# A change to a kernel

A Trainium2 kernel in Tile. Each change is traced through the code before it is run; then its result is given, and at the end why.

## The inputs

From the reference program:

~~~python
D_MODEL = 2048
BATCH = 1
SEQ = 256
DEPTH = 1
GRID_W = 64
D_MIX = D_MODEL
NH_A = 4
DH_A = D_MIX // 2 // NH_A
W_A = NH_A * DH_A
NH_B = 8
DH_B = (D_MIX - W_A) // NH_B
W_B = NH_B * DH_B
CHUNK = 64
WIN_ROWS_MAX = 8
WIN_COLS = 16
D_FF = ((8 * D_MODEL // 3 + 255) // 256) * 256
CONV_W = 3
N_MOD = 6
N_GATES = 4 * NH_A
IN_SIZES = (W_A, W_A, W_A, W_A, N_GATES, W_B, W_B, W_B)
IN_COLS = sum(IN_SIZES)
IN_SPLITS = tuple(int(s) for s in np.cumsum(IN_SIZES)[:-1])
EPS = 1e-6
kernel_name = 'hybrid_mlstm_natten_convglu_adaln_block'
_drawn_inputs = setup_inputs
def setup_inputs(seed: int = 0) -> dict:
    key = jax.random.key(seed)
    ks = jax.random.split(key, 20)
    nrm = jax.random.normal
    f32 = jnp.float32
    x = nrm(ks[0], (BATCH, SEQ, D_MODEL), f32)
    c = nrm(ks[1], (BATCH, D_MODEL), f32)
    w_ada = nrm(ks[2], (DEPTH, D_MODEL, N_MOD * D_MODEL), f32) * (0.5 * D_MODEL ** -0.5)
    b_ada = nrm(ks[3], (DEPTH, N_MOD * D_MODEL), f32) * 0.02
    g_norm1 = 1.0 + 0.02 * nrm(ks[4], (DEPTH, D_MODEL), f32)
    w_in = nrm(ks[5], (DEPTH, D_MODEL, IN_COLS), f32) * D_MODEL ** -0.5
    gk = jax.random.split(ks[6], 4)
    b_gates = jnp.concatenate([
        0.1 * nrm(gk[0], (DEPTH, NH_A), f32),
        3.0 + 0.5 * nrm(gk[1], (DEPTH, NH_A), f32),
        0.1 * nrm(gk[2], (DEPTH, NH_A), f32),
        3.0 + 0.5 * nrm(gk[3], (DEPTH, NH_A), f32),
    ], axis=-1)
    g_head_a = 1.0 + 0.02 * nrm(ks[7], (DEPTH, W_A), f32)
    rpb = 0.1 * nrm(ks[8], (DEPTH, NH_B, 2 * WIN_ROWS_MAX - 1, 2 * WIN_COLS - 1), f32)
    w_out = nrm(ks[9], (DEPTH, D_MIX, D_MODEL), f32) * D_MIX ** -0.5
    g_norm2 = 1.0 + 0.02 * nrm(ks[10], (DEPTH, D_MODEL), f32)
    w_up = nrm(ks[11], (DEPTH, D_MODEL, 2 * D_FF), f32) * D_MODEL ** -0.5
    conv_w = nrm(ks[12], (DEPTH, CONV_W, D_FF), f32) * CONV_W ** -0.5
    conv_b = 0.02 * nrm(ks[13], (DEPTH, D_FF), f32)
    w_down = nrm(ks[14], (DEPTH, D_FF, D_MODEL), f32) * D_FF ** -0.5
    g_final = 1.0 + 0.02 * nrm(ks[15], (D_MODEL,), f32)
    return {'x': x, 'c': c, 'w_ada': w_ada, 'b_ada': b_ada, 'g_norm1': g_norm1, 'w_in': w_in,
            'b_gates': b_gates, 'g_head_a': g_head_a, 'rpb': rpb, 'w_out': w_out, 'g_norm2': g_norm2,
            'w_up': w_up, 'conv_w': conv_w, 'conv_b': conv_b, 'w_down': w_down, 'g_final': g_final}
def setup_inputs(seed=0):
    import zlib
    import numpy as np
    out = dict(_drawn_inputs(seed))
    spreads = {}
    factors = {'g_norm1': 8.0,
     'g_head_a': 32.517,
     'rpb': 8.0,
     'g_norm2': 8.0,
     'conv_b': 24.079,
     'g_final': 7.602}
    for name, (base, spread) in spreads.items():
        noise = np.random.default_rng([zlib.crc32(name.encode()), seed]).standard_normal(out[name].shape)
        drawn = base * np.exp(spread * noise) if base else spread * noise
        out[name] = __import__('jax').numpy.asarray(drawn.astype(out[name].dtype))
    for name, factor in factors.items():
        out[name] = (out[name] * factor).astype(out[name].dtype)
    return out
~~~

## The kernel

This version passes the check below. Parts that the changes do not touch are left out, as marked.

~~~python
from contextlib import ExitStack
import concourse.bass as bass
import concourse.tile as tile
from concourse import mybir
from concourse._compat import with_exitstack
F32 = mybir.dt.float32
F32R = mybir.dt.float32r
AF = mybir.ActivationFunctionType
ALU = mybir.AluOpType
AX = mybir.AxisListType
PSUM = bass.MemoryType.PSUM
P = 128
D = 2048
KT = D // P
S = 256
ST = S // P
NH_A = 4
DH_A = 256
NH_B = 8
DH_B = 128
GW = 64
WIN = 16
FF = 5632
FT = FF // P
# ... lines 25 to 30 stand in the diff
CHUNK_COLS = {}
for _i, _n in enumerate(("qa", "ka", "va", "oa")):
    for _h in range(2):
        CHUNK_COLS[f"{_n}{_h}"] = _i * 1024 + _h * 512
for _i, _n in enumerate(("qb", "kb", "vb")):
    for _h in range(2):
        CHUNK_COLS[f"{_n}{_h}"] = 4112 + _i * 1024 + _h * 512
GATE_COL = 4096
CHUNK_ORDER = ("oa0", "qa0", "ka0", "va0", "oa1", "qa1", "ka1", "va1", "qb0", "kb0", "vb0", "qb1", "kb1", "vb1")
SH1, SC1, GA1, SH2, SC2, GA2 = range(6)
def splits(n, step):
    return [(a, min(a + step, n)) for a in range(0, n, step)]
def group_bounds():
    out, k = [], 0
    for g in KGROUPS:
# ... lines 46 to 73 stand in the diff
    NCOL[_n] = (_at, _at + _w)
    _at += _w
NCOLS = _at
NCONST = 7 * P + GW
@with_exitstack
def block_kernel(ctx, tc, xT_d, cols_d, bg_d, rpb_d, ada_d, win_d, wg_d, wout_d, wup_d, wdown_d, const_d, sel_d, out_d):
    nc = tc.nc
    V, A, T, G = nc.vector, nc.scalar, nc.tensor, nc.gpsimd
    cpool = ctx.enter_context(tc.tile_pool(name="cpool", bufs=1))
    ring = ctx.enter_context(tc.tile_pool(name="ring", bufs=1))
    wpool = ctx.enter_context(tc.tile_pool(name="wpool", bufs=1))
    cols = cpool.tile([P, NCOLS], F32, name="cols")
    ones = cpool.tile([P, P], F32, name="ones")
    ident = cpool.tile([P, P], F32, name="ident")
    xT = cpool.tile([P, KT, S], F32, name="xT")
# ... lines 89 to 108 stand in the diff
        wh = wpool.tile([P, PIECE], F32R, name="wh", tag="wh", bufs=WH_BUFS)[:, : nk * w].rearrange("p (a b) -> p a b", a=nk)
        wl = wpool.tile([P, PIECE], F32R, name="wl", tag="wl", bufs=WL_BUFS)[:, : nk * w].rearrange("p (a b) -> p a b", a=nk)
        A.copy(wh, wr)
        V.tensor_sub(wl, wr, wh.bitcast(F32))
        return wh, wl
    def hl_tiles():
        hh = ring.tile([P, S], F32R, name="hh", tag="hh", bufs=HH_BUFS)
        hl = ring.tile([P, S], F32R, name="hl", tag="hl", bufs=HH_BUFS)
        return hh, hl
    def mm_w(acc, wh, wl, k, h, first, last, nn=4):
        for n in range(nn):
            w_h, w_l = (w[:, k, n * P : (n + 1) * P] for w in (wh, wl))
            st = first and n % 2 == 0
            T.matmul(acc[:, n, :], w_h, h[0], start=st, stop=False, skip_group_check=True)
            T.matmul(acc[:, n, :], w_h, h[1], start=False, stop=False, skip_group_check=True)
            T.matmul(acc[:, n, :], w_l, h[0], start=False, stop=last, skip_group_check=True)
    def mm_x(acc, wh, wl, k, h, first, last):
        for t in range(ST):
            h_h, h_l = (x[:, t * P : (t + 1) * P] for x in h)
            T.matmul(acc[:, t, :], h_h, wh[:, k, :], start=first, stop=False, skip_group_check=True)
            T.matmul(acc[:, t, :], h_h, wl[:, k, :], start=False, stop=False, skip_group_check=True)
            T.matmul(acc[:, t, :], h_l, wh[:, k, :], start=False, stop=last, skip_group_check=True)
    def rsqrt(pool, out, v, shape):
        y = pool.tile(shape, F32, name="rs_y", tag="t1k", bufs=t1_bufs[0])
        q = pool.tile(shape, F32, name="rs_q", tag="t1k", bufs=t1_bufs[0])
        A.activation(y, v, AF.Ln)
        A.activation(y, y, AF.Exp, scale=-0.5)
        V.tensor_mul(q, y, y)
        V.scalar_tensor_tensor(q, q, -0.5, v, ALU.mult, ALU.mult)
        V.scalar_tensor_tensor(out, q, 1.5, y, ALU.add, ALU.mult)
    def rstd_bcast(pool, out, ss):
        v = pool.tile([P, S], F32, name="rs_v", tag="t1k", bufs=t1_bufs[0])
        V.tensor_scalar(v, ss, 1.0 / D, EPS, ALU.mult, ALU.add)
        rsqrt(pool, out, v, [P, S])
    def make_h(pool, k, part, rstd, shift):
        t = pool.tile([P, S], F32, name="h_t", tag="t1k", bufs=t1_bufs[0])
        hh, hl = hl_tiles()
        V.scalar_tensor_tensor(t, xT[:, k, :], acol[:, part, k : k + 1], rstd, ALU.mult, ALU.mult)
# ... lines 147 to 186 stand in the diff
        def load(self, steps, over):
            self.run()
            self.steps, self.i, self.over, self.t = steps, 0, max(1, over), 0
        def tick(self):
            self.t += 1
            while self.i < len(self.steps) and self.i < self.t * len(self.steps) / self.over:
                self.steps[self.i]()
                self.i += 1
        def run(self):
            while self.i < len(self.steps):
                self.steps[self.i]()
# ... lines 198 to 204 stand in the diff
    accp = pstack.enter_context(tc.tile_pool(name="accp", bufs=2, space=PSUM))
    psp = pstack.enter_context(tc.tile_pool(name="psp", bufs=4, space=PSUM))
    def ps():
        return psp.tile([P, 512], F32, name="ps", tag="ps")
    maskw = ppool.tile([P, 2, 3, P], F32, name="maskw")
    nmask = ppool.tile([P, GW], F32, name="nmask")
    sel = ppool.tile([4, 4, P], F32, name="sel")
    triU = ppool.tile([P, P], F32, name="triU")
    triL = ppool.tile([P, P], F32, name="triL")
    nc.sync.dma_start(cols, cols_d)
    nc.scalar.dma_start(ident, const_d[:, 0:P])
    nc.scalar.dma_start(maskw, const_d[:, P : 7 * P].rearrange("p (d b c) -> p d b c", d=2, b=3))
    nc.scalar.dma_start(nmask, const_d[:, 7 * P : 7 * P + GW])
    nc.scalar.dma_start(sel, sel_d)
    V.memset(ones, 1.0)
    V.tensor_scalar(triU, maskw[:, 0, 0, :], 0.0, None, ALU.is_equal)
    V.tensor_scalar(triL, maskw[:, 1, 0, :], 0.0, None, ALU.is_equal)
    A.activation(small, col("c"), AF.Exp, scale=-1.0)
# ... lines 223 to 228 stand in the diff
    def sumsq_steps():
        ssb = ps()
        for k in range(KT):
            sq = apool.tile([P, S], F32, name="sq", tag="t1k", bufs=t1_bufs[0])
            A.activation(sq, xT[:, k, :], AF.Square)
# ... lines 234 to 242 stand in the diff
    nc.sync.dma_start(wg, wg_d)
    wgh = ppool.tile([P, KT, 16], F32R, name="wgh")
    wgl = ppool.tile([P, KT, 16], F32R, name="wgl")
    A.copy(wgh, wg)
    V.tensor_sub(wgl, wg, wgh.bitcast(F32))
    btab = ppool.tile([P, NH_B, 6, GW], F32, name="btab")
    def load_bias():
        rev = apool.tile([P, P], F32, name="rev", tag="t1k", bufs=t1_bufs[0])
        nc.sync.dma_start(rev, const_d[:, 7 * P + GW : 8 * P + GW])
        for h in range(NH_B):
            raw = wpool.tile([P, PIECE], F32, name="wr", tag="wr", bufs=WR_BUFS)[:, : 6 * GW]
            for rl in range(2):
                src = bass.AP(rpb_d.tensor, (h * 15 + 5 - rl) * 127, [[1, GW], [127, 6], [1, GW]])
                nc.sync.dma_start(raw[rl * GW : (rl + 1) * GW].rearrange("p (a b) -> p a b", b=GW), src)
            tp = ps()
            T.matmul(tp[:, : 6 * GW], rev, raw, start=True, stop=True)
            V.tensor_tensor(btab[:, h], tp[:, : 6 * GW].rearrange("p (a b) -> p a b", b=GW), nmask.unsqueeze(1).to_broadcast([P, 6, GW]), ALU.add)
    res = {}
    for n in ("qb", "kb", "qa", "ka", "oa"):
        res[n] = ppool.tile([P, 8, S], F32, name=f"r_{n}")
    res["vb"] = ppool.tile([P, ST, 1024], F32, name="r_vb")
    res["va"] = ppool.tile([P, ST, NH_A, DH_A + 1], F32, name="r_va")
    gat = ppool.tile([P, ST, 16], F32, name="gat")
    V.memset(res["va"][:, :, :, DH_A : DH_A + 1], 1.0)
    mix = [None] * KT
    def natten(h):
        qT, kT, vb = res["qb"], res["kb"], res["vb"]
        scp = ps()
        for t in range(ST):
            T.matmul(scp[:, t * S : (t + 1) * S], qT[:, h, t * P : (t + 1) * P], kT[:, h, :], start=True, stop=True)
        s = apool.tile([P, ST, S], F32, name="n_s", tag="t2k", bufs=2)
        mx = apool.tile([P, ST], F32, name="n_mx", tag="n_mx", bufs=2)
# ... lines 275 to 288 stand in the diff
                T.transpose(tp[:, u * S + t * P : u * S + (t + 1) * P], s[:, t, u * P : (u + 1) * P], ident)
        pT = apool.tile([P, ST, S], F32, name="n_pT", tag="t2kT", bufs=2)
        A.copy(pT, tp.rearrange("p (a b) -> p a b", a=ST))
        av = ps()
        for u in range(ST):
            T.matmul(av[:, :S], vb[:, u, h * DH_B : (h + 1) * DH_B], pT[:, u, :], start=u == 0, stop=u == ST - 1)
        hh, hl = hl_tiles()
        A.copy(hh, av[:, :S])
        V.tensor_sub(hl, av[:, :S], hh.bitcast(F32))
        mix[8 + h] = (hh, hl)
    gst = {}
    def mlstm_gates():
        lf = ppool.tile([P, ST, 2, 4], F32, name="g_lf")
        t1 = ppool.tile([P, ST, 2, 4], F32, name="g_t1")
        gi = ppool.tile([P, ST, 2, 4], F32, name="g_gi")
        fc = ppool.tile([P, ST, 2, 4], F32, name="g_fc")
        enm = ppool.tile([P, ST, 2, 4], F32, name="g_enm")
        mr = ppool.tile([4, 2, S], F32, name="g_mr")
        gv = gat.rearrange("p t (d w h) -> p t d w h", d=2, w=2)
        for t in range(ST):
            V.tensor_add(gat[:, t], gat[:, t], bgb)
            V.scalar_tensor_tensor(t1[:, t], gv[:, t, :, 1, :], -1.0, gv[:, t, :, 1, :], ALU.mult, ALU.min)
        A.activation(t1, t1, AF.Exp)
        A.activation(t1, t1, AF.Ln, bias=1.0)
        for t in range(ST):
            V.scalar_tensor_tensor(lf[:, t], gv[:, t, :, 1, :], 0.0, t1[:, t], ALU.min, ALU.subtract)
        fp = ps()
        for t in range(ST):
            for d in range(2):
# ... lines 318 to 320 left out
                T.matmul(o, tri, lf[:, t, d, :], start=True, stop=not far)
                if far:
                    T.matmul(o, ones, lf[:, 1 - t, d, :], start=False, stop=True)
        V.tensor_copy(fc.rearrange("p t d h -> p (t d h)"), fp[:, :16])
        for t in range(ST):
            V.tensor_sub(gi[:, t], gv[:, t, :, 0, :], fc[:, t])
        gp = ps()
        for d in range(2):
            for t in range(ST):
                T.transpose(gp[0:4, d * S + t * P : d * S + (t + 1) * P], gi[:, t, d, :], ident)
        V.tensor_copy(mr.rearrange("p d s -> p (d s)"), gp[0:4, :])
        fwd = mr[:, 0, :]
        for j in range(8):
            s = 1 << j
            to = mr[:, 0, :] if j == 7 else apool.tile([4, S], F32, name="g_mf", tag="t1k", bufs=t1_bufs[0])
            A.copy(to[:, 0:s], fwd[:, 0:s])
# ... lines 337 to 339 left out
        mp = ps()
        for t in range(ST):
            for d in range(2):
                T.transpose(mp[:, t * 8 + d * 4 : t * 8 + d * 4 + 4], mr[:, d, t * P : (t + 1) * P], ident[0:4, 0:4])
        V.tensor_add(enm.rearrange("p t d h -> p (t d h)"), fc.rearrange("p t d h -> p (t d h)"), mp[:, :16])
        A.activation(enm, enm, AF.Exp, scale=-1.0)
        gst.update(gi=gi, enm=enm, mr=mr)
    hbuf = {}
    def mlstm(h):
        qT, kT, va = res["qa"], res["ka"], res["va"]
        gi, enm, mr = gst["gi"], gst["enm"], gst["mr"]
        sp = ps()
        for u in range(ST):
            for k in range(2):
                T.matmul(sp[:, u * S : (u + 1) * S], kT[:, 2 * h + k, u * P : (u + 1) * P], qT[:, 2 * h + k, :], start=k == 0, stop=k == 1)
        at = []
        for d in range(2):
            mb = ps()
            wide = (0, 256) if d == 0 else (128, 384)
            T.matmul(mb[:, wide[0] : wide[1]], sel[:, h, :], mr[:, d, :], start=True, stop=True)
            rest, t = ((256, 384), 1) if d == 0 else ((0, 128), 0)
            T.matmul(mb[:, rest[0] : rest[1]], sel[:, h, :], mr[:, d, t * P : (t + 1) * P], start=True, stop=True)
            e = apool.tile([P, 3 * P], F32, name="m_e", tag="m_e", bufs=3)
# ... lines 363 to 366 left out
            for lo, hi, u in sv:
                A.activation(e[:, lo:hi], e[:, lo:hi], AF.Exp, scale=-1.0, bias=gi[:, u, d, h : h + 1])
            for lo, hi, u in sv:
                src = sp[:, u * S + (0 if u == 0 else (P if d == 0 else 0)) :][:, : hi - lo]
                V.scalar_tensor_tensor(a[:, lo:hi], src, DH_A ** -0.5, e[:, lo:hi], ALU.mult, ALU.mult)
            at.append(a)
        hs = apool.tile([P, ST, DH_A], F32, name="m_h", tag="t2k", bufs=2)
        ss = apool.tile([P, ST], F32, name="m_ss", tag="m_ss", bufs=2)
        for t in range(ST):
            nums = []
            for d in range(2):
                nu = ps()
                if d == 0:
                    blocks = [(0, 0)] if t == 0 else [(1, 0), (2, 1)]
                else:
                    blocks = [(0, 0), (1, 1)] if t == 0 else [(2, 1)]
                for i, (b, u) in enumerate(blocks):
                    T.matmul(nu[:, : DH_A + 1], at[d][:, b * P : (b + 1) * P], va[:, u, h, :], start=i == 0, stop=i == len(blocks) - 1)
                nums.append(nu)
            r = apool.tile([P, 2], F32, name="m_r", tag="m_r", bufs=4)
            for d in range(2):
                den = nums[d][:, DH_A : DH_A + 1]
                V.scalar_tensor_tensor(r[:, d : d + 1], den, -1.0, enm[:, t, d, h : h + 1], ALU.mult, ALU.max)
                V.tensor_tensor(r[:, d : d + 1], den, r[:, d : d + 1], ALU.max)
            V.reciprocal(r, r)
            A.activation(hs[:, t, :], nums[0][:, :DH_A], AF.Copy, scale=r[:, 0:1])
            V.scalar_tensor_tensor(hs[:, t, :], nums[1][:, :DH_A], r[:, 1:2], hs[:, t, :], ALU.mult, ALU.add)
            sq = apool.tile([P, S], F32, name="sq", tag="t1k", bufs=t1_bufs[0])
            A.activation(sq, hs[:, t, :], AF.Square, accum_out=ss[:, t : t + 1])
        V.tensor_scalar(ss, ss, 1.0 / DH_A, EPS, ALU.mult, ALU.add)
        rstd = apool.tile([P, ST], F32, name="m_rs", tag="m_rs", bufs=2)
        y = apool.tile([P, ST], F32, name="m_y", tag="m_y", bufs=2)
        q = apool.tile([P, ST], F32, name="m_q", tag="m_q", bufs=2)
        A.activation(y, ss, AF.Ln)
        A.activation(y, y, AF.Exp, scale=-0.5)
        V.tensor_mul(q, y, y)
        V.scalar_tensor_tensor(q, q, -0.5, ss, ALU.mult, ALU.mult)
        V.scalar_tensor_tensor(rstd, q, 1.5, y, ALU.add, ALU.mult)
        for t in range(ST):
            V.tensor_scalar(hs[:, t, :], hs[:, t, :], rstd[:, t : t + 1], None, ALU.mult)
        tp = ps()
# ... lines 408 to 416 stand in the diff
            k = 2 * h + e
            m = apool.tile([P, S], F32, name="m_m", tag="t1k", bufs=t1_bufs[0])
            V.scalar_tensor_tensor(m, hbuf[h][:, e, :], cols[:, g0 + k : g0 + k + 1], res["oa"][:, k, :], ALU.mult, ALU.mult)
            hh, hl = hl_tiles()
            A.copy(hh, m)
            V.tensor_sub(hl, m, hh.bitcast(F32))
            mix[k] = (hh, hl)
    def sigmoid_oa(i):
        o = res["oa"][:, 4 * i : 4 * i + 4, :]
        A.activation(o, o, AF.Exp, scale=-1.0)
        V.tensor_scalar(o, o, 1.0, None, ALU.add)
        V.reciprocal(o, o)
    bounds = group_bounds()
    hT = [None] * KT
    for gi, (k0, k1) in enumerate(bounds):
        last_g = gi == len(bounds) - 1
        pump.run()
        for k in range(k0, k1):
# ... lines 435 to 445 stand in the diff
                h_h, h_l = (x[:, t * P : (t + 1) * P] for x in hT[k])
                o = gp[:, t * 16 : (t + 1) * 16]
                T.matmul(o, h_h, wgh[:, k, :], start=k == k0, stop=False)
                T.matmul(o, h_h, wgl[:, k, :], start=False, stop=False)
                T.matmul(o, h_l, wgh[:, k, :], start=False, stop=k == k1 - 1)
        gf = gat.rearrange("p a b -> p (a b)")
        if gi == 0:
            V.tensor_copy(gf, gp[:, :32])
        else:
            V.tensor_add(gf, gf, gp[:, :32])
        if last_g:
            mlstm_gates()
        if gi == len(bounds) - 2:
            load_bias()
        for c in CHUNK_ORDER:
            n, i = c[:2], int(c[2])
            acc = accp.tile([P, 1024], F32, name="acc", tag="acc")
            xform = n in ("va", "vb")
            av = acc.rearrange("p (a b) -> p a b", b=512 if xform else S)
            for a, b in splits(k1 - k0, 2):
                wh, wl = fetch_split("win", b - a, CH)
                for k in range(a, b):
                    (mm_x if xform else mm_w)(av, wh, wl, k - a, hT[k0 + k], k == 0, k == k1 - k0 - 1)
                pump.tick()
            if n == "va":
                pairs = [(res["va"][:, t, 2 * i : 2 * i + 2, 0:DH_A], av[:, t, :].rearrange("p (h e) -> p h e", h=2)) for t in range(ST)]
            elif n == "vb":
# ... lines 473 to 475 left out
            for o, s in pairs:
                if gi == 0:
                    A.copy(o, s)
# ... lines 479 to 493 left out
    ss2 = ps()
    done_n = []
    def wout_part(acc, ks, first, last):
        for a in range(0, len(ks), 2):
            wh, wl = fetch_split("wout", 2, CH)
            for j in range(2):
                k = ks[a + j]
                mm_w(acc, wh, wl, j, mix[k], first and a + j == 0, last and a + j == len(ks) - 1)
            pump.tick()
    def wout_close(acc, c):
        for n in range(4):
            j = 4 * c + n
            V.scalar_tensor_tensor(xT[:, j, :], acc[:, n, :], modc[:, GA1, j : j + 1], xT[:, j, :], ALU.mult, ALU.add)
            sq = apool.tile([P, S], F32, name="sq", tag="t1k", bufs=t1_bufs[0])
            A.activation(sq, xT[:, j, :], AF.Square)
            T.matmul(ss2[:, :S], ones, sq, start=j == 0, stop=j == KT - 1)
    KA, KB = list(range(8)), list(range(8, 16))
    acc0, acc1 = (accp.tile([P, 4, S], F32, name=f"acc_o{i}", tag="acc") for i in range(2))
    wout_part(acc0, KA, True, False)
    wout_part(acc1, KA, True, False)
    wout_part(acc0, KB, False, True)
    wout_part(acc1, KB, False, True)
    pump.run()
    wout_close(acc0, 0)
    wout_close(acc1, 1)
    for c in (2, 3):
        acc = accp.tile([P, 4, S], F32, name="acc_o", tag="acc")
        wout_part(acc, KA + KB, True, True)
        wout_close(acc, c)
    rstd2 = cpool.tile([P, S], F32, name="rstd2")
    rstd_bcast(apool, rstd2, ss2[:, :S])
    dummy = cpool.tile([P, 1], F32, name="dummy")
    A.activation(dummy, rstd2[:, 0:1], AF.Gelu)
    pstack.close()
# ... lines 528 to 571 stand in the diff
            wh, wl = fetch_split("wdown", 2, CH)
            for k in range(2):
                j = a + k
                mm_w(acc, wh, wl, k, (aTh[:, j, :], aTl[:, j, :]), j == 0, j == FT - 1)
        for n in range(4):
            j = 4 * c + n
            V.scalar_tensor_tensor(xT[:, j, :], acc[:, n, :], modc[:, GA2, j : j + 1], xT[:, j, :], ALU.mult, ALU.add)
            sq = upool.tile([P, S], F32, name="sq_u", tag="t1k", bufs=t1_bufs[0])
            A.activation(sq, xT[:, j, :], AF.Square)
            T.matmul(ss3[:, :S], ones, sq, start=j == 0, stop=j == KT - 1)
    rstd3 = cpool.tile([P, S], F32, name="rstd3")
    rstd_bcast(upool, rstd3, ss3[:, :S])
    gf0 = NCOL["gf"][0]
    for j in range(KT):
        V.scalar_tensor_tensor(xT[:, j, :], xT[:, j, :], cols[:, gf0 + j : gf0 + j + 1], rstd3, ALU.mult, ALU.mult)
        if j % 4 == 3:
            nc.sync.dma_start(out_d[:, j - 3 : j + 1, :], xT[:, j - 3 : j + 1, :])
T1_BUFS = (5, 9)
WR_BUFS = 6
WH_BUFS = 3
WL_BUFS = 3
HH_BUFS = 16
LATE = 20
def tiles(w, rows, c0, c1):
    return w[rows[0] * P : rows[1] * P, c0:c1].reshape(rows[1] - rows[0], P, c1 - c0).transpose(1, 0, 2).ravel()
def lay_out(inputs):
    import numpy as np
    x, c = inputs["x"], inputs["c"]
# ... lines 600 to 611 stand in the diff
            c0 = CHUNK_COLS[n]
            for a, b in splits(k1 - k0, 2):
                win.append(tiles(w_in, (k0 + a, k0 + b), c0, c0 + CH))
    wout = []
    for n, halves in ((0, (0,)), (1, (0,)), (0, (1,)), (1, (1,)), (2, (0, 1)), (3, (0, 1))):
        for half in halves:
# ... lines 618 to 627 stand in the diff
            wdown.append(tiles(w_down, (k, k + 2), n * CH, (n + 1) * CH))
    cols = np.concatenate(
        [columns(v) for v in (c[0], inputs["g_norm1"][0], inputs["g_norm2"][0], inputs["g_final"], inputs["b_ada"][0])]
        + [columns(inputs["conv_w"][0][i]) for i in range(3)]
        + [columns(inputs["conv_b"][0]), columns(inputs["g_head_a"][0])],
        axis=1,
    )
    rpb = np.zeros((NH_B, 15, 127), np.float32)
    rpb[:, :, 48:79] = inputs["rpb"][0]
    s = np.arange(P)
    const = np.zeros((P, P + NCONST), np.float32)
    const[:, 0:P] = np.eye(P)
    for d, off in enumerate((s[:, None] > s[None, :], s[:, None] < s[None, :])):
        for b in (0, 2):
            const[:, (1 + 3 * d + b) * P : (2 + 3 * d + b) * P] = np.where(off, BIG, 0.0)
    cc = np.arange(GW)
# ... lines 644 to 650 stand in the diff
    return {
        "xT": np.ascontiguousarray(x[0].T.reshape(KT, P, S).transpose(1, 0, 2)),
        "cols": np.ascontiguousarray(cols),
        "bg": np.ascontiguousarray(inputs["b_gates"].reshape(1, 16)),
        "rpb": rpb,
        "ada": cat(ada),
        "win": cat(win),
        "wg": np.ascontiguousarray(w_in[:, GATE_COL : GATE_COL + 16].reshape(KT, P, 16).transpose(1, 0, 2)),
        "wout": cat(wout),
        "wup": cat(wup),
        "wdown": cat(wdown),
        "const": const,
        "sel": sel,
    }
def kernel(**inputs):
    import numpy as _np
    import concourse.bacc as _bacc
    import concourse.tile as _tile
    from concourse.bass_utils import run_bass_kernel_spmd as _run
    inputs = {n: _np.asarray(a) for n, a in inputs.items()}
    laid = lay_out(inputs)
    nc = _bacc.Bacc("TRN2", target_bir_lowering=False, num_devices=1)
    arrays, args = {}, []
    for n, a in laid.items():
        arrays[f"in_{n}"] = a
        args.append(nc.dram_tensor(f"in_{n}", a.shape, F32, kind="ExternalInput").ap())
    args.append(nc.dram_tensor("out_0", (P, KT, S), F32, kind="ExternalOutput").ap())
# ... lines 678 to 682 left out
~~~

## The check

Each version is built for the chip and then run in the instruction-level simulator with its race detector on. The run must end, and the outputs must be finite and agree with the reference within bounds. A version can fail by a data race, a semaphore race, a deadlock, NaN or inf, wrong values, a read of memory that it has not written, or a refusal by the build. The simulator fills memory that was never written with NaN and refuses most reads of bytes that still belong to an earlier tile. Tile gives a tile its slot at its first write; tiles of one tag take their slots in the order in which the code first writes them, while other ready work may be reordered; a deadlock over slots is found when the kernel is built.

## Change 1, to the kernel above

~~~diff
--- before.py
+++ after.py
@@ -25,6 +25,9 @@
 EPS = 1e-6
 BIG = 1e30
 KGROUPS = (2, 3, 5, 6)
+K_EARLY = 12
+PROG = 3
+MODES = {"in0": "p", "in1": "pd", "in2": "d", "in3": "d", "ga1": "d", "up_a": "d", "up_b": "p", "ga2": "d"}
 CH = 512
 ADA_W = 1024
 PIECE = 1024
@@ -46,28 +49,34 @@
         out.append((k, k + g))
         k += g
     return out
-def ada_blocks():
-    first = []
-    for k0, k1 in group_bounds():
-        cols = []
-        for k in range(k0, k1):
-            cols += [(SC1, k), (SH1, k)]
-        n = -(-len(cols) // (ADA_W // P))
-        per = -(-len(cols) // n)
-        first.append([cols[a:b] for a, b in splits(len(cols), per)])
-    later = []
-    for k in range(0, KT, ADA_W // P // 2):
-        cols = []
-        for j in range(k, k + ADA_W // P // 2):
-            cols += [(SC2, j), (SH2, j)]
-        later.append(cols)
-    gates1 = [[(GA1, k) for k in range(a, b)] for a, b in splits(KT, ADA_W // P)]
-    gates2 = [[(GA2, k) for k in range(a, b)] for a, b in splits(KT, ADA_W // P)]
-    return first, later, gates1, gates2
-def ada_pieces(block):
-    w = len(block) * P
-    nk = max(1, PIECE // w)
-    return splits(KT, nk)
+def up_order():
+    return [(kind, c) for c in range(FF // CH) for kind in "gu"]
+def sections():
+    out = {}
+    for g, (k0, k1) in enumerate(group_bounds()):
+        out[f"in{g}"] = [(p, k) for k in range(k0, k1) for p in (SC1, SH1)]
+    out["ga1"] = [(GA1, k) for k in range(KT)]
+    out["up_a"] = [(p, k) for k in range(K_EARLY) for p in (SC2, SH2)]
+    out["up_b"] = [(p, k) for k in range(K_EARLY, KT) for p in (SC2, SH2)]
+    out["ga2"] = [(GA2, k) for k in range(KT)]
+    return out
+def ada_plan():
+    plan, at = {}, 0
+    for name, todo in sections().items():
+        modes, i, blocks = MODES[name], 0, []
+        while todo:
+            mode = modes[min(i, len(modes) - 1)]
+            i += 1
+            n = min(len(todo), 4 if mode == "p" else ADA_W // P)
+            cols, todo = todo[:n], todo[n:]
+            nk = max(1, PIECE // (n * P))
+            pieces = []
+            for k0, k1 in splits(KT, nk):
+                pieces.append((k0, k1, at))
+                at += P * n * P * (k1 - k0)
+            blocks.append((mode, cols, pieces))
+        plan[name] = blocks
+    return plan
 NCOL = {}
 _at = 0
 for _n, _w in (("c", 16), ("g1", 16), ("g2", 16), ("gf", 16), ("bada", 96), ("cw", 3 * FT), ("cb", FT), ("gh", 8)):
@@ -89,20 +98,22 @@
     modc = cpool.tile([P, 6, KT], F32, name="modc")
     acol = cpool.tile([P, 2, KT], F32, name="acol")
     sc = cpool.tile([P, KT], F32, name="sc")
+    cpad = cpool.tile([P, KT, 32], F32, name="cpad")
     small = cpool.tile([P, KT], F32, name="small")
     def col(name):
         a, b = NCOL[name]
         return cols[:, a:b]
-    flat_at = {"ada": 0, "win": 0, "wout": 0, "wup": 0, "wdown": 0}
-    flat_src = {"ada": ada_d, "win": win_d, "wout": wout_d, "wup": wup_d, "wdown": wdown_d}
+    flat_at = {"win": 0, "wout": 0, "wup": 0, "wdown": 0}
+    flat_src = {"win": win_d, "wout": wout_d, "wup": wup_d, "wdown": wdown_d}
     def fetch(src, shape):
-        n = 1
-        for s in shape:
-            n *= s
-        t = wpool.tile([P, PIECE], F32, name="wr", tag="wr", bufs=WR_BUFS)
+        n = shape[0] * shape[1]
         a = flat_at[src]
         flat_at[src] = a + P * n
-        nc.sync.dma_start(t[:, :n], flat_src[src][a : a + P * n].rearrange("(p n) -> p n", p=P))
+        return fetch_at(flat_src[src], a, shape)
+    def fetch_at(src, a, shape):
+        n = shape[0] * shape[1]
+        t = wpool.tile([P, PIECE], F32, name="wr", tag="wr", bufs=WR_BUFS)
+        nc.sync.dma_start(t[:, :n], src[a : a + P * n].rearrange("(p n) -> p n", p=P))
         return t[:, :n].rearrange("p (a b) -> p a b", a=shape[0])
     def fetch_split(src, nk, w):
         wr = fetch(src, (nk, w))
@@ -147,40 +158,58 @@
         A.activation(hh, t, AF.Identity, bias=modc[:, shift, k : k + 1])
         V.scalar_tensor_tensor(hl, t, modc[:, shift, k : k + 1], hh.bitcast(F32), ALU.add, ALU.subtract)
         return hh, hl
-    def ada_steps(block, psum, finish):
-        w = len(block) * P
+    def ada_block(block, psum):
+        mode, todo, pieces = block
+        w = len(todo) * P
         state = {}
-        def piece(k0, k1):
-            wr = fetch("ada", (k1 - k0, w))
-            if k0 == 0:
-                state["acc"] = wpool.tile([P, ADA_W], F32, name="aacc", tag="aacc", bufs=2)
-            acc = state["acc"][:, :w]
-            for k in range(k0, k1):
-                if k == 0:
-                    V.tensor_scalar(acc, wr[:, 0, :], sc[:, 0:1], None, ALU.mult)
-                else:
-                    V.scalar_tensor_tensor(acc, wr[:, k - k0, :], sc[:, k : k + 1], acc, ALU.mult, ALU.add)
+        def piece(k0, k1, at):
+            wr = fetch_at(ada_d, at, (k1 - k0, w))
+            if mode == "p":
+                if k0 == 0:
+                    state["acc"] = psum.tile([P, 512], F32, name="ps_ada", tag="ps")
+                for k in range(k0, k1):
+                    j = 32 * (k % 4)
+                    T.matmul(state["acc"][j : j + 32, :w], cpad[:, k, :], wr[:, k - k0, :], start=k < 4, stop=k >= KT - 4)
+            else:
+                if k0 == 0:
+                    state["acc"] = wpool.tile([P, ADA_W], F32, name="aacc", tag="aacc", bufs=1)
+                acc = state["acc"][:, :w]
+                for k in range(k0, k1):
+                    if k == 0:
+                        V.tensor_scalar(acc, wr[:, 0, :], sc[:, 0:1], None, ALU.mult)
+                    else:
+                        V.scalar_tensor_tensor(acc, wr[:, k - k0, :], sc[:, k : k + 1], acc, ALU.mult, ALU.add)
         def close():
             acc = state["acc"]
-            for a, b in splits(len(block), 4):
+            if mode == "p":
+                acc = wpool.tile([P, 512], F32, name="aacp", tag="aacp", bufs=1)
+                A.copy(acc[:, :w], state["acc"][:, :w])
+            for a, b in splits(len(todo), 4):
                 tp = psum.tile([P, 512], F32, name="ps", tag="ps")
                 for i in range(a, b):
                     T.transpose(tp[:, (i - a) * P : (i - a + 1) * P], acc[:, i * P : (i + 1) * P], ident)
                 for i in range(a, b):
-                    part, k = block[i]
-                    junk = wpool.tile([P, P], F32, name="junk", tag="junk", bufs=2)
+                    part, k = todo[i]
+                    junk = wpool.tile([P, P], F32, name="junk", tag="junk", bufs=1)
                     A.activation(junk, tp[:, (i - a) * P : (i - a + 1) * P], AF.Identity, accum_out=modc[:, part, k : k + 1])
-            for part in sorted({p for p, _ in block}):
-                ks = [k for p, k in block if p == part]
+            for part in sorted({p for p, _ in todo}):
+                ks = [k for p, k in todo if p == part]
                 k0, k1 = ks[0], ks[-1] + 1
                 b0 = NCOL["bada"][0] + part * KT
                 V.tensor_add(modc[:, part, k0:k1], modc[:, part, k0:k1], cols[:, b0 + k0 : b0 + k1])
                 if part in (SC1, SC2):
                     g = col("g1") if part == SC1 else col("g2")
                     V.scalar_tensor_tensor(acol[:, 0 if part == SC1 else 1, k0:k1], modc[:, part, k0:k1], 1.0, g[:, k0:k1], ALU.add, ALU.mult)
-        steps = [(lambda a=a, b=b: piece(a, b)) for a, b in ada_pieces(block)]
-        steps.append(close)
-        return steps
+        return [lambda q=q: piece(*q) for q in pieces] + [close]
+    def ada_steps(names, psum):
+        chains = {"p": [], "d": []}
+        for name in names:
+            for block in plan[name]:
+                chains[block[0]] += ada_block(block, psum)
+        both = []
+        for chain in chains.values():
+            both += [((i + 1) / len(chain), s) for i, s in enumerate(chain)]
+        return [s for _, s in sorted(both, key=lambda v: v[0])]
     class Pump:
         def __init__(self):
             self.steps, self.i = [], 0
@@ -198,7 +227,7 @@
                 self.i += 1
     t1_bufs = [T1_BUFS[0]]
     pump = Pump()
-    first_b, later_b, gates1_b, gates2_b = ada_blocks()
+    plan = ada_plan()
     pstack = ctx.enter_context(ExitStack())
     ppool = pstack.enter_context(tc.tile_pool(name="ppool", bufs=1))
     apool = pstack.enter_context(tc.tile_pool(name="apool", bufs=1))
@@ -223,6 +252,8 @@
     V.tensor_scalar(small, small, 1.0, None, ALU.add)
     V.reciprocal(small, small)
     V.tensor_mul(sc, small, col("c"))
+    V.memset(cpad, 0.0)
+    V.tensor_copy(cpad[:, :, 0:1], sc.unsqueeze(2))
     for a in range(0, KT, 4):
         nc.sync.dma_start(xT[:, a : a + 4, :], xT_d[:, a : a + 4, :])
     rstd1 = ppool.tile([P, S], F32, name="rstd1")
@@ -234,9 +265,8 @@
             T.matmul(ssb[:, :S], ones, sq, start=k == 0, stop=k == KT - 1)
         rstd_bcast(apool, rstd1, ssb[:, :S])
     sumsq_steps()
-    for b in first_b[0]:
-        for s in ada_steps(b, psp, None):
-            s()
+    for s in ada_steps(["in0"], psp):
+        s()
     bgb = ppool.tile([P, 16], F32, name="bgb")
     nc.scalar.dma_start(bgb, bg_d.to_broadcast([P, 16]))
     wg = wpool.tile([P, PIECE], F32, name="wr", tag="wr", bufs=WR_BUFS)[:, : KT * 16].rearrange("p (a b) -> p a b", b=16)
@@ -275,14 +305,14 @@
         sm = apool.tile([P, ST], F32, name="n_sm", tag="n_sm", bufs=2)
         for t in range(ST):
             j = 2 - 2 * t
-            V.scalar_tensor_tensor(s[:, t, :], scp[:, t * S : (t + 1) * S], DH_B ** -0.5,
-                                   btab[:, h, j : j + 4, :].rearrange("p a b -> p (a b)"), ALU.mult, ALU.add)
-        V.tensor_reduce(mx, s, AX.X, ALU.max, negate=True)
+            V.tensor_tensor_reduce(s[:, t, :], scp[:, t * S : (t + 1) * S], btab[:, h, j : j + 4, :].rearrange("p a b -> p (a b)"),
+                                   DH_B ** -0.5, -3e38, ALU.add, ALU.max, mx[:, t : t + 1])
+        V.tensor_scalar(mx, mx, -1.0, None, ALU.mult)
         for t in range(ST):
             A.activation(s[:, t, :], s[:, t, :], AF.Exp, bias=mx[:, t : t + 1], accum_out=sm[:, t : t + 1])
         V.reciprocal(sm, sm)
         for t in range(ST):
-            V.tensor_scalar(s[:, t, :], s[:, t, :], sm[:, t : t + 1], None, ALU.mult)
+            A.activation(s[:, t, :], s[:, t, :], AF.Copy, scale=sm[:, t : t + 1])
         tp = ps()
         for u in range(ST):
             for t in range(ST):
@@ -408,9 +438,7 @@
         for e in range(2):
             for t in range(ST):
                 T.transpose(tp[:, e * S + t * P : e * S + (t + 1) * P], hs[:, t, e * P : (e + 1) * P], ident)
-        hT = apool.tile([P, 2, S], F32, name="m_hT", tag="t2kT", bufs=2)
-        V.tensor_copy(hT, tp.rearrange("p (a b) -> p a b", a=2))
-        hbuf[h] = hT
+        hbuf[h] = tp.rearrange("p (a b) -> p a b", a=2)
     def mlstm_out(h):
         g0 = NCOL["gh"][0]
         for e in range(2):
@@ -435,11 +463,9 @@
             hT[k] = make_h(apool, k, 0, rstd1, SH1)
         npc = len(CHUNK_ORDER) * len(splits(k1 - k0, 2))
         if not last_g:
-            steps = [s for b in first_b[gi + 1] for s in ada_steps(b, psp, None)]
-            pump.load(steps, npc)
+            pump.load(ada_steps([f"in{gi + 1}"], psp), npc)
         else:
-            steps = [s for b in later_b + gates1_b for s in ada_steps(b, psp, None)]
-            pump.load(steps, npc + LATE)
+            pump.load(ada_steps(["ga1", "up_a"], psp), npc + LATE)
         gp = ps()
         for t in range(ST):
             for k in range(k0, k1):
@@ -528,44 +554,57 @@
     t1_bufs[0] = T1_BUFS[1]
     upool = ctx.enter_context(tc.tile_pool(name="upool", bufs=1))
     accu = ctx.enter_context(tc.tile_pool(name="accu", bufs=3, space=PSUM))
-    psu = ctx.enter_context(tc.tile_pool(name="psu", bufs=1, space=PSUM))
-    h2 = [make_h(upool, k, 1, rstd2, SH2) for k in range(KT)]
+    psu = ctx.enter_context(tc.tile_pool(name="psu", bufs=2, space=PSUM))
+    h2 = [None] * KT
     aTh = upool.tile([P, FT, S], F32R, name="aTh")
     aTl = upool.tile([P, FT, S], F32R, name="aTl")
-    steps = [s for b in gates2_b for s in ada_steps(b, psu, None)]
-    NU = FF // CH
-    pump.load(steps, NU * 16 - 16)
     cw0, cb0 = NCOL["cw"][0], NCOL["cb"][0]
-    for c in range(NU):
-        accs = []
-        for half in range(2):
-            acc = accu.tile([P, 4, S], F32, name="acc_u", tag="acc_u")
-            accs.append(acc)
-            for a in range(0, KT, 2):
-                wh, wl = fetch_split("wup", 2, CH)
-                for k in range(2):
-                    mm_w(acc, wh, wl, k, h2[a + k], a + k == 0, a + k == KT - 1)
-                if c > 0:
-                    pump.tick()
-            if half == 0:
-                gs = []
-                for n in range(4):
-                    j = 4 * c + n
-                    g = upool.tile([P, S], F32, name="g_c", tag="t1k", bufs=t1_bufs[0])
-                    w0, w1, w2 = (cols[:, cw0 + i * FT + j : cw0 + i * FT + j + 1] for i in range(3))
-                    A.activation(g, acc[:, n, :], AF.Identity, scale=w1, bias=cols[:, cb0 + j : cb0 + j + 1])
-                    V.scalar_tensor_tensor(g[:, 1:S], acc[:, n, 0 : S - 1], w0, g[:, 1:S], ALU.mult, ALU.add)
-                    V.scalar_tensor_tensor(g[:, 0 : S - 1], acc[:, n, 1:S], w2, g[:, 0 : S - 1], ALU.mult, ALU.add)
-                    A.activation(g, g, AF.Gelu)
-                    gs.append(g)
+    gated = {}
+    def up_piece(acc, k0):
+        wh, wl = fetch_split("wup", 2, CH)
+        for k in range(2):
+            mm_w(acc, wh, wl, k, h2[k0 + k], k0 + k == 0, k0 + k == KT - 1)
+    def up_close(kind, c, acc):
         for n in range(4):
             j = 4 * c + n
-            V.tensor_mul(gs[n], gs[n], accs[1][:, n, :])
-            A.copy(aTh[:, j, :], gs[n])
-            V.tensor_sub(aTl[:, j, :], gs[n], aTh[:, j, :].bitcast(F32))
+            if kind == "g":
+                g = upool.tile([P, S], F32, name="g_c", tag="t1k", bufs=t1_bufs[0])
+                w0, w1, w2 = (cols[:, cw0 + i * FT + j : cw0 + i * FT + j + 1] for i in range(3))
+                A.activation(g, acc[:, n, :], AF.Identity, scale=w1, bias=cols[:, cb0 + j : cb0 + j + 1])
+                V.scalar_tensor_tensor(g[:, 1:S], acc[:, n, 0 : S - 1], w0, g[:, 1:S], ALU.mult, ALU.add)
+                V.scalar_tensor_tensor(g[:, 0 : S - 1], acc[:, n, 1:S], w2, g[:, 0 : S - 1], ALU.mult, ALU.add)
+                A.activation(g, g, AF.Gelu)
+                gated[j] = g
+            else:
+                g = gated.pop(j)
+                V.tensor_mul(g, g, acc[:, n, :])
+                A.copy(aTh[:, j, :], g)
+                V.tensor_sub(aTl[:, j, :], g, aTh[:, j, :].bitcast(F32))
+    def new_acc():
+        return accu.tile([P, 4, S], F32, name="acc_u", tag="acc_u")
+    order = up_order()
+    accs = [new_acc() for _ in range(PROG)]
+    pump.load(ada_steps(["up_b"], psu), max(1, K_EARLY // 2 - 1))
+    for k0 in range(0, KT, 2):
+        if k0 >= K_EARLY:
+            pump.run()
+        for k in (k0, k0 + 1):
+            h2[k] = make_h(upool, k, 1, rstd2, SH2)
+        for acc in accs:
+            up_piece(acc, k0)
+        pump.tick()
+    for (kind, c), acc in zip(order, accs):
+        up_close(kind, c, acc)
+    pump.load(ada_steps(["ga2"], psu), (len(order) - PROG) * 8 - 8)
+    for kind, c in order[PROG:]:
+        acc = new_acc()
+        for k0 in range(0, KT, 2):
+            up_piece(acc, k0)
+            pump.tick()
+        up_close(kind, c, acc)
     pump.run()
     A.activation(dummy, dummy, AF.Exp)
-    ss3 = psu.tile([P, 512], F32, name="ss3", tag="ps3", bufs=1)
+    ss3 = psu.tile([P, 512], F32, name="ss3", tag="ps")
     for c in range(4):
         acc = accu.tile([P, 4, S], F32, name="acc_d", tag="acc_u")
         for a in range(0, FT, 2):
@@ -600,12 +639,12 @@
     w_ada, w_in, w_out, w_up, w_down = (inputs[n][0] for n in ("w_ada", "w_in", "w_out", "w_up", "w_down"))
     def columns(v):
         return v.reshape(-1, P).T
-    first, later, gates1, gates2 = ada_blocks()
     ada = []
-    for b in [b for g in first for b in g] + later + gates1 + gates2:
-        blk = np.concatenate([w_ada[:, (p * KT + k) * P : (p * KT + k + 1) * P] for p, k in b], axis=1)
-        for k0, k1 in ada_pieces(b):
-            ada.append(tiles(blk, (k0, k1), 0, blk.shape[1]))
+    for blocks in ada_plan().values():
+        for _, todo, pieces in blocks:
+            blk = np.concatenate([w_ada[:, (p * KT + k) * P : (p * KT + k + 1) * P] for p, k in todo], axis=1)
+            for k0, k1, _ in pieces:
+                ada.append(tiles(blk, (k0, k1), 0, blk.shape[1]))
     win = []
     for k0, k1 in group_bounds():
         for n in CHUNK_ORDER:
@@ -618,10 +657,11 @@
             for k in range(half * 8, half * 8 + 8, 2):
                 wout.append(tiles(w_out, (k, k + 2), n * CH, (n + 1) * CH))
     wup = []
-    for n in range(FF // CH):
-        for base in (FF, 0):
-            for k in range(0, KT, 2):
-                wup.append(tiles(w_up, (k, k + 2), base + n * CH, base + (n + 1) * CH))
+    steps = [(k, q) for k in range(0, KT, 2) for q in up_order()[:PROG]]
+    steps += [(k, q) for q in up_order()[PROG:] for k in range(0, KT, 2)]
+    for k, (kind, n) in steps:
+        base = n * CH + (FF if kind == "g" else 0)
+        wup.append(tiles(w_up, (k, k + 2), base, base + CH))
     wdown = []
     for n in range(4):
         for k in range(0, FT, 2):
@@ -644,7 +684,7 @@
     start = np.clip(cc - WIN // 2, 0, GW - WIN)[:, None]
     ok = (cc[None, :] >= start) & (cc[None, :] < start + WIN)
     const[:, 7 * P : 7 * P + GW] = np.tile(np.where(ok, 0.0, -BIG), (2, 1))
-    const[s, 7 * P + GW + (s // GW) * GW + GW - 1 - s % GW] = 1.0
+    const[s, 7 * P + GW + (s // GW) * GW + GW - 1 - s % GW] = DH_B ** 0.5
     sel = np.zeros((4, 4, P), np.float32)
     sel[np.arange(4), np.arange(4)] = 1.0
     cat = lambda ps: np.ascontiguousarray(np.concatenate(ps))
~~~

### Trace

1. Hunks in order.
 - Constants: `K_EARLY`, `PROG`, `MODES`.
 - `ada_plan` replaces `ada_blocks` and gives explicit `at` offsets into `ada_d`.
 - New `cpad` [P,16,32]; `fetch_at` on tag `wr`.
 - `ada_block` gains mode "p": PSUM tag `ps`, SBUF tag `aacp`; `aacc` and `junk` drop to one slot.
 - `ada_steps` merges the chains. `cpad` is filled.
 - `natten` uses `tensor_tensor_reduce` and a ScalarE scaling.
 - `hbuf[h]` stays in PSUM.
 - The up phase runs three accumulators side by side; `psu` has two slots and `ss3` joins tag `ps`.
 - Host: `ada` and `wup` order, and `rev` scaled by `DH_B ** 0.5`.

2. Plan against host data. in0 has 4 columns (k=0,1), one "p" block, w=512, nk=2, 8 pieces. in1 has 6: a "p" block of 4 and a "d" block of 2 (w=256, nk=4, 4 pieces). in2 splits 8+2, in3 8+4, ga1 8+8, up_a 8+8+8, up_b 4+4 as "p", ga2 8+8. Every block with scale and shift is even, so no pair is split, and `ks` per part is contiguous. `at += P * n * P * (k1 - k0)` equals the element count of `tiles(blk, (k0, k1), 0, w)`, and `fetch_at` reads `P * n` with n=(k1-k0)*w. The host walks `ada_plan()` in the same order. Does merging two chains disturb the offsets? No: each piece carries its own `at`.

3. Mode "p" accumulation. k=0..3 write partitions 0:32, 32:64, 64:96, 96:128 with `start=k < 4`; k=4..11 add; k=12..15 stop. Could the start at k=1 clear the bits of the k=0 group? The Trainium skill's PSUM page says a first matmul clears the bank only on the 32-partition quadrants it writes, and that groups in different quadrants of one bank are independent. Each quadrant therefore keeps k, k+4, k+8, k+12. Output starts 0/32/64/96 are legal column tiles, and all use the full row span, so there is no clash of row tiles. w=512 fp32 is exactly one bank.

4. Does anything read unwritten rows? `cpad` is memset, then `cpad[:, :, 0:1]` takes `sc`, shape [P,16,1] on both sides. The matmul writes all 32 rows of each quadrant, 31 of them zero. `A.copy(acc[:, :w], ...)` then covers 128 written partitions. The transpose and `accum_out` sum the four partial rows, giving the full K sum. Mode "d" sums 128 rows as before. Values agree.

5. Single-slot tags. `aacc` is held from the first piece to the transposes of its own `close`; the next "d" block comes later in the same chain. `aacp` is written and consumed inside one close. `junk` is only written. These close.

6. PSUM slots during the input phase: `psp` 4 banks, `accp` 2x2 banks, total 8. With in1 pumped at gi=0, `ps_ada` sits in one slot, `gp` in another until its copy, and each close needs one `tp`. The merged list has the p chain's 9 steps and the d chain's 5; both closes land at 1.0, one after the other. `load_bias` runs at gi=2 with only "d" blocks pumped, and the last group pumps ga1 and up_a, also "d". No long-held `ps_ada` meets natten or mLSTM work.

7. `hbuf[h] = tp.rearrange(...)` keeps a bank until `mlstm_out(h)`. The calls are in lines left out. With one or two held, `mlstm` needs `sp` plus one `mb` at a time, then the two `nu`, then `tp`: two free slots suffice. `natten` needs `scp`, then `tp`, then `av`, one after another. The former `m_hT` had two slots in `t2kT`, in the same order of first writes, so retaining all four at once is not suggested; the number held is not printed. `mlstm_out` reads one PSUM tensor, a pointer scalar and one SBUF tensor, which VectorE may do.

8. natten arithmetic. `rev` now yields sqrt(128)*rpb, plus nmask 0 or -1e30. The reduce call is given scale `DH_B ** -0.5`, ops add and max, start -3e38. Read as (qk + btab)*scale, this is qk/11.31 + rpb, and masked entries are about -8.8e28, whose exponential is 0. `mx` gets the row maximum, then is negated by `tensor_scalar`, replacing `negate=True`. Is any other user of `rev` or `btab` left unscaled? `rev` feeds only `load_bias`, and `btab` only natten, so both ends changed. One PSUM and one SBUF input are legal. Normalising by `AF.Copy` with an AP scale is a form already used on `hs`.

9. Up phase. `accu` is 3 tiles x 2 banks = 6, `psu` 2, total 8. The first three accumulators are g0, u0, g1. Trips: k0=0 makes h2[0], h2[1] and fetches three pieces; the host emits `(k, q)` for k outer and the first three q, the same order. Afterwards the host has q outer, k inner, as the loop over `order[PROG:]` does. Base FF belongs to "g", as half 0 had it.

10. Is modc ready for h2? up_a covers k below 12 and is drained by the `pump.run()` before `wout_close`. up_b has 2*(8+1)=18 steps over 5; the ticks after k0=0,2,4,6,8 finish it, and k0=12 calls `pump.run()` as well. Slots in `psu`: ps_ada, tp, ps_ada, tp; the copy to `aacp` precedes tp's transposes. None of these steps waits on the three accumulators. `wr` fetches come in consumption order, so six slots cannot form a cycle here.

11. `t1k` has 9 slots in this phase. After g0 four `g_c` are live; u0 pops them; g1 leaves four until u1, whose accumulator reuses the slot freed by g0's close. Four plus temporaries of `make_h` fit. h2 takes 16 pairs from `HH_BUFS`=16; the mix tiles are finished by the wout matmuls. ga2 runs as "d", with up to two `tp` per close in two slots, and `ss3` takes one after the pump is empty.

12. SBUF: cpad +2048, aacp +2048, aacc -4096, junk -512 bytes per partition. The sum shrinks by 512, and `t2kT` does not grow.

13. Weighing: no certain fault appears. The riskiest new access is the group of four open accumulations in one bank, opened by `state["acc"][j : j + 32, :w]` with `start=k < 4`, one start per quadrant. What remains is the unseen timing of `mlstm_out` and the operand order of `tensor_tensor_reduce`, which the matching `DH_B ** 0.5` supports. The forecast is a pass.

Verdict before the run: it passes the check (chance of passing: 80 in 100).

### Result

The version passed the check.

## Why change 1 passed

A near version read memory that it had not written, or went out of bounds:

~~~text
RuntimeError: Attempt to read data for sbuf tensor acol_69 (id: 11) accessed memory that's uninitialized
~~~

From that version to this one (the hunks that bear on the fault; 3 others are left out):

~~~diff
--- before.py
+++ after.py
@@ -552,42 +555,55 @@
     upool = ctx.enter_context(tc.tile_pool(name="upool", bufs=1))
     accu = ctx.enter_context(tc.tile_pool(name="accu", bufs=3, space=PSUM))
-    psu = ctx.enter_context(tc.tile_pool(name="psu", bufs=1, space=PSUM))
-    h2 = [make_h(upool, k, 1, rstd2, SH2) for k in range(KT)]
+    psu = ctx.enter_context(tc.tile_pool(name="psu", bufs=2, space=PSUM))
+    h2 = [None] * KT
     aTh = upool.tile([P, FT, S], F32R, name="aTh")
     aTl = upool.tile([P, FT, S], F32R, name="aTl")
-    steps = ada_steps(["ga2"], psu)
-    NU = FF // CH
-    pump.load(steps, NU * 16 - 16)
     cw0, cb0 = NCOL["cw"][0], NCOL["cb"][0]
-    for c in range(NU):
-        accs = []
-        for half in range(2):
-            acc = accu.tile([P, 4, S], F32, name="acc_u", tag="acc_u")
-            accs.append(acc)
-            for a in range(0, KT, 2):
-                wh, wl = fetch_split("wup", 2, CH)
-                for k in range(2):
-                    mm_w(acc, wh, wl, k, h2[a + k], a + k == 0, a + k == KT - 1)
-                if c > 0:
-                    pump.tick()
-            if half == 0:
-                gs = []
-                for n in range(4):
-                    j = 4 * c + n
-                    g = upool.tile([P, S], F32, name="g_c", tag="t1k", bufs=t1_bufs[0])
-                    w0, w1, w2 = (cols[:, cw0 + i * FT + j : cw0 + i * FT + j + 1] for i in range(3))
-                    A.activation(g, acc[:, n, :], AF.Identity, scale=w1, bias=cols[:, cb0 + j : cb0 + j + 1])
-                    V.scalar_tensor_tensor(g[:, 1:S], acc[:, n, 0 : S - 1], w0, g[:, 1:S], ALU.mult, ALU.add)
-                    V.scalar_tensor_tensor(g[:, 0 : S - 1], acc[:, n, 1:S], w2, g[:, 0 : S - 1], ALU.mult, ALU.add)
-                    A.activation(g, g, AF.Gelu)
-                    gs.append(g)
+    gated = {}
+    def up_piece(acc, k0):
+        wh, wl = fetch_split("wup", 2, CH)
+        for k in range(2):
+            mm_w(acc, wh, wl, k, h2[k0 + k], k0 + k == 0, k0 + k == KT - 1)
+    def up_close(kind, c, acc):
         for n in range(4):
             j = 4 * c + n
-            V.tensor_mul(gs[n], gs[n], accs[1][:, n, :])
-            A.copy(aTh[:, j, :], gs[n])
-            V.tensor_sub(aTl[:, j, :], gs[n], aTh[:, j, :].bitcast(F32))
+            if kind == "g":
+                g = upool.tile([P, S], F32, name="g_c", tag="t1k", bufs=t1_bufs[0])
+                w0, w1, w2 = (cols[:, cw0 + i * FT + j : cw0 + i * FT + j + 1] for i in range(3))
+                A.activation(g, acc[:, n, :], AF.Identity, scale=w1, bias=cols[:, cb0 + j : cb0 + j + 1])
+                V.scalar_tensor_tensor(g[:, 1:S], acc[:, n, 0 : S - 1], w0, g[:, 1:S], ALU.mult, ALU.add)
+                V.scalar_tensor_tensor(g[:, 0 : S - 1], acc[:, n, 1:S], w2, g[:, 0 : S - 1], ALU.mult, ALU.add)
+                A.activation(g, g, AF.Gelu)
+                gated[j] = g
+            else:
+                g = gated.pop(j)
+                V.tensor_mul(g, g, acc[:, n, :])
+                A.copy(aTh[:, j, :], g)
+                V.tensor_sub(aTl[:, j, :], g, aTh[:, j, :].bitcast(F32))
+    def new_acc():
+        return accu.tile([P, 4, S], F32, name="acc_u", tag="acc_u")
+    order = up_order()
+    accs = [new_acc() for _ in range(PROG)]
+    pump.load(ada_steps(["up_b"], psu), max(1, K_EARLY // 2 - 1))
+    for k0 in range(0, KT, 2):
+        if k0 >= K_EARLY:
+            pump.run()
+        for k in (k0, k0 + 1):
+            h2[k] = make_h(upool, k, 1, rstd2, SH2)
+        for acc in accs:
+            up_piece(acc, k0)
+        pump.tick()
+    for (kind, c), acc in zip(order, accs):
+        up_close(kind, c, acc)
+    pump.load(ada_steps(["ga2"], psu), (len(order) - PROG) * 8 - 8)
+    for kind, c in order[PROG:]:
+        acc = new_acc()
+        for k0 in range(0, KT, 2):
+            up_piece(acc, k0)
+            pump.tick()
+        up_close(kind, c, acc)
     pump.run()
     A.activation(dummy, dummy, AF.Exp)
-    ss3 = psu.tile([P, 512], F32, name="ss3", tag="ps3", bufs=1)
+    ss3 = psu.tile([P, 512], F32, name="ss3", tag="ps")
     for c in range(4):
         acc = accu.tile([P, 4, S], F32, name="acc_d", tag="acc_u")
~~~

The riskiest point is that `h2` for k = 12 to 15 needs `acol[:, 1, 12:16]` and `modc` for SC2 and SH2, and the last input group now loads only `["ga1", "up_a"]`, where `up_a` covers `range(K_EARLY)`, k = 0 to 11.

The line that writes the rest is `pump.load(ada_steps(["up_b"], psu), max(1, K_EARLY // 2 - 1))`. It has 18 steps spread over 5 ticks, so the tick after k0 = 8 completes them, and `if k0 >= K_EARLY: pump.run()` guarantees it before k0 = 12. `make_h` is called inside that loop, after the writes in program order.

The near version instead ran `h2 = [make_h(upool, k, 1, rstd2, SH2) for k in range(KT)]` at once and then loaded only `["ga2"]`. No printed line of it emits `up_b`. The first operation of `make_h` reads `acol[:, part, k : k + 1]`, which fits the message naming `acol_69`. The slice is not named; k = 12 is likely.

The deciding rule comes from the check and the message: a version can fail by a read of memory never written. The code shows who writes each column.

The other new risk, four accumulation groups in one bank, is kept right by one `start` per 32-partition quadrant, as the Trainium skill's PSUM page states.

On a chip. No chip run of this version is shown, and a pass in the simulator leaves that open.

The trace in hindsight. Step 10 decided it: it asked whether `modc` is ready, counted 18 steps over 5 ticks and quoted the `pump.run()` at k0 = 12. It did not name `acol`, but the same close writes both. Recounted and right: the block splits, 8 PSUM banks in each phase, the 512-byte net shrink. Step 7 rested on left-out lines, the calls of `mlstm_out`, and guessed how many banks are held; the pass settles that they fit. Step 8's operand order for `tensor_tensor_reduce` was inferred, and the pass supports it in the simulator.

To carry over. When a change splits a precomputation into sections that a pump emits later, check that each section is loaded somewhere and fully emitted before the first consumer of its columns is traced.
